# A change to a kernel

A Trainium2 kernel in Tile. Each change is traced through the code before it is run; then its result is given, and at the end why.

## The inputs

From the reference program:

~~~python
D_MODEL = 1024
BATCH = 1
SEQ = 512
DEPTH = 2
HEAD_DIM = 64
ATTN_WIDTH = D_MODEL // 2
CONV_WIDTH = D_MODEL - ATTN_WIDTH
N_ATTN_HEADS = ATTN_WIDTH // HEAD_DIM
N_CONV_GROUPS = CONV_WIDTH // HEAD_DIM
IN_PROJ_WIDTH = 3 * ATTN_WIDTH + 3 * CONV_WIDTH
CONV_K = 3
ROPE_DIM = HEAD_DIM // 4
ROPE_THETA = 500000.0
DILATED_BRANCHES = ((128, 1), (512, 4), (2048, 16))
FFN_HIDDEN = ((8 * D_MODEL // 3 + 255) // 256) * 256
RMS_EPS = 1e-6
NEG_INF = -1e30
kernel_name = "hybrid_dilated_attn_shortconv_encoder"
_drawn_inputs = setup_inputs
def setup_inputs(seed: int = 0) -> dict:
    key = jax.random.key(seed)
    ks = jax.random.split(key, 16)
    f32 = jnp.float32
    def gain(k, shape):
        return 1.0 + 0.02 * jax.random.normal(k, shape, f32)
    x = jax.random.normal(ks[0], (BATCH, SEQ, D_MODEL), f32)
    offsets = jax.random.randint(ks[1], (BATCH, 1), 0, 1024, dtype=jnp.int32)
    positions = (jnp.arange(SEQ, dtype=jnp.int32)[None, :] + offsets).astype(jnp.int32)
    return {
        "x": x,
        "positions": positions,
        "pre_mix_norm": gain(ks[2], (DEPTH, D_MODEL)),
        "w_in": jax.random.normal(ks[3], (DEPTH, D_MODEL, IN_PROJ_WIDTH), f32) * D_MODEL ** -0.5,
        "conv_w": jax.random.normal(ks[4], (DEPTH, CONV_K, CONV_WIDTH), f32) * CONV_K ** -0.5,
        "attn_out_norm": gain(ks[5], (DEPTH, ATTN_WIDTH)),
        "conv_out_norm": gain(ks[6], (DEPTH, CONV_WIDTH)),
        "w_out": jax.random.normal(ks[7], (DEPTH, D_MODEL, D_MODEL), f32) * D_MODEL ** -0.5,
        "post_mix_norm": gain(ks[8], (DEPTH, D_MODEL)),
        "pre_ffn_norm": gain(ks[9], (DEPTH, D_MODEL)),
        "w_gate_up": jax.random.normal(ks[10], (DEPTH, D_MODEL, 2 * FFN_HIDDEN), f32) * D_MODEL ** -0.5,
        "w_down": jax.random.normal(ks[11], (DEPTH, FFN_HIDDEN, D_MODEL), f32) * FFN_HIDDEN ** -0.5,
        "post_ffn_norm": gain(ks[12], (DEPTH, D_MODEL)),
    }
def setup_inputs(seed=0):
    import zlib
    import numpy as np
    out = dict(_drawn_inputs(seed))
    spreads = {}
    factors = {'attn_out_norm': 3.064, 'conv_out_norm': 3.359, 'post_ffn_norm': 3.426}
    for name, (base, spread) in spreads.items():
        noise = np.random.default_rng([zlib.crc32(name.encode()), seed]).standard_normal(out[name].shape)
        drawn = base * np.exp(spread * noise) if base else spread * noise
        out[name] = __import__('jax').numpy.asarray(drawn.astype(out[name].dtype))
    for name, factor in factors.items():
        out[name] = (out[name] * factor).astype(out[name].dtype)
    return out
~~~

## The kernel

This version passes the check below.

~~~python
from contextlib import ExitStack
import numpy as np
import concourse.bass as bass
import concourse.tile as tile
from concourse import mybir
from concourse._compat import with_exitstack
from concourse.masks import make_identity
F32 = mybir.dt.float32
F32R = mybir.dt.float32r
I32 = mybir.dt.int32
AF = mybir.ActivationFunctionType
ALU = mybir.AluOpType
PSUM = bass.MemoryType.PSUM
P = 128
S = 512
D = 1024
DEPTH = 2
NT = S // P
KT = D // P
FFN = 2816
MT = FFN // P
NCHUNK = 49
EPS = 1e-6
MAGIC = 12582912.0
C_ATT, C_CNV, C_TAP = 0, 4, 8
RAW_AHEAD, LOOK, WBUFS = 1, 3, 4
NDIRECT = 6
PACE = (1,)
def _pi_parts():
    two_pi = 2.0 * np.pi
    parts = []
    rest = two_pi
    for _ in range(2):
        m, e = np.frexp(rest)
        p = np.ldexp(np.floor(np.ldexp(m, 11)), int(e) - 11)
        parts.append(float(p))
        rest -= p
    parts.append(float(np.float32(rest)))
    return parts
@with_exitstack
def encoder(ctx: ExitStack, tc: tile.TileContext, x, pos, freqs, mask, cols, rows, w, out):
    nc = tc.nc
    cpool = ctx.enter_context(tc.tile_pool(name="cpool", bufs=1))
    sb = ctx.enter_context(tc.tile_pool(name="sb", bufs=1))
    ps = ctx.enter_context(tc.tile_pool(name="ps", bufs=1, space=PSUM))
    uid = [0]
    def nm(base):
        uid[0] += 1
        return f"{base}_{uid[0]}"
    def big(shape, dt=F32):
        return sb.tile(shape, dt, tag="big", bufs=12, name=nm("big"))
    def tmp(shape, dt=F32):
        return sb.tile(shape, dt, tag="tmp", bufs=4, name=nm("tmp"))
    def mid(shape, dt=F32):
        return sb.tile(shape, dt, tag="mid", bufs=3, name=nm("mid"))
    def small(n, dt=F32):
        return sb.tile([P, n], dt, tag="small", bufs=24, name=nm("small"))
    def bank(tag):
        return ps.tile([P, 512], F32, tag=tag, bufs={"acc": 4, "att": 3, "pv": 1}[tag], name=nm(tag))
    x_sb = []
    for t in range(NT):
        xt = cpool.tile([P, D], F32, tag=f"x{t}", name=f"x{t}")
        nc.sync.dma_start(xt, x[t * P:(t + 1) * P, :])
        x_sb.append(xt)
    def load_row(l, i):
        g = sb.tile([P, D], F32, tag="gain", bufs=2, name=nm("gain"))
        nc.scalar.dma_start(g, rows[l, i].partition_broadcast(P))
        return g
    gain0 = load_row(0, 0)
    ident = cpool.tile([P, P], F32, tag="ident", name="ident")
    make_identity(nc, ident)
    col_sb = cpool.tile([P, DEPTH, 20], F32, tag="cols", name="col_sb")
    nc.scalar.dma_start(col_sb, cols)
    pos_sb = cpool.tile([P, NT], I32, tag="pos", name="pos_sb")
    nc.scalar.dma_start(pos_sb, pos)
    frq_sb = cpool.tile([P, 8], F32, tag="frq", name="frq_sb")
    nc.scalar.dma_start(frq_sb, freqs.partition_broadcast(P))
    mask_sb = cpool.tile([P, 896], F32, tag="mask", name="mask_sb")
    nc.scalar.dma_start(mask_sb, mask)
    ones = cpool.tile([P, 2], F32, tag="ones", name="ones")
    nc.gpsimd.memset(ones, 1.0)
    raws = {}
    halves = {}
    def split_half(i):
        if i >= 2 * DEPTH * NCHUNK or i in halves:
            return
        n = i // 2
        for c in range(n, min(n + RAW_AHEAD, DEPTH * NCHUNK - 1) + 1):
            if c not in raws:
                raws[c] = sb.tile([P, 2048], F32, tag="raw", bufs=RAW_AHEAD + 1, name=nm("raw"))
                nc.sync.dma_start(raws[c], w[c])
        src = raws[n][:, (i % 2) * 1024:(i % 2) * 1024 + 1024]
        hi = sb.tile([P, 1024], F32R, tag="wh", bufs=WBUFS, name=nm("wh"))
        lo = sb.tile([P, 1024], F32R, tag="wl", bufs=WBUFS, name=nm("wl"))
        nc.scalar.copy(hi, src)
        nc.vector.tensor_sub(lo, src, hi.bitcast(F32))
        halves[i] = (hi, lo)
    def take(n, h, keep=None):
        i = 2 * n + h
        keep = i if keep is None else keep
        for k in range(i, min(i + LOOK, keep + WBUFS - 1) + 1):
            split_half(k)
        return halves[i]
    def mm3(o, sh, sl, mh, ml, start, stop):
        nc.tensor.matmul(o, sh, mh, start=start, stop=False)
        nc.tensor.matmul(o, sh, ml, start=False, stop=False)
        nc.tensor.matmul(o, sl, mh, start=False, stop=stop)
    def rsqrt_mean(s0, s1, n, k):
        v = small(k)
        if s1 is None:
            nc.vector.tensor_scalar(v, s0, n * EPS, None, op0=ALU.add)
        else:
            nc.vector.tensor_scalar(v, s0, s1, n * EPS, op0=ALU.add, op1=ALU.add)
        yi = small(k, I32)
        nc.vector.tensor_scalar(yi, v.bitcast(I32), 1, None, op0=ALU.logical_shift_right)
        y = small(k)
        nc.vector.tensor_scalar(y.bitcast(I32), yi, -1.0, float(0x5F3759DF), op0=ALU.mult, op1=ALU.add)
        for it in range(3):
            f = float(n) ** 0.5 if it == 2 else 1.0
            t = small(k)
            if k == 1:
                nc.vector.scalar_tensor_tensor(t, y, v, y, op0=ALU.mult, op1=ALU.mult)
            else:
                nc.vector.tensor_mul(t, y, y)
                nc.vector.tensor_mul(t, t, v)
            nc.vector.tensor_scalar(t, t, -0.5 * f, 1.5 * f, op0=ALU.mult, op1=ALU.add)
            y2 = small(k)
            nc.vector.tensor_mul(y2, y, t)
            y = y2
        return y
    def new_hT():
        return [[big([P, 4, S], F32R) for _ in range(2)] for _ in range(2)]
    def normed(t, gain):
        h = mid([P, D])
        ss = small(1)
        nc.scalar.activation(h, x_sb[t], AF.Square, accum_out=ss)
        r = rsqrt_mean(ss, None, D, 1)
        nc.vector.scalar_tensor_tensor(h, x_sb[t], r, gain, op0=ALU.mult, op1=ALU.mult)
        return h
    def transposed(t, h, hT, tag):
        for g in range(2):
            b = bank(tag)
            for k in range(4):
                nc.tensor.transpose(b[:, k * P:(k + 1) * P], h[:, (4 * g + k) * P:(4 * g + k + 1) * P], ident)
            b4 = b.rearrange("p (k t) -> p k t", k=4)
            hi = hT[0][g][:, :, t * P:(t + 1) * P]
            lo = hT[1][g][:, :, t * P:(t + 1) * P]
            nc.scalar.copy(hi, b4)
            nc.vector.tensor_sub(lo, b4, hi.bitcast(F32))
    def pair_part(n, accs, hT, c0, c1, step=None, keep=None):
        for kt in range(KT):
            hi, lo = take(n, kt // 4, keep)
            for m in range(2):
                b = (kt % 4) * 256 + m * P
                mm3(accs[m][:, c0:c1], hi[:, b:b + P], lo[:, b:b + P], hT[0][kt // 4][:, kt % 4, c0:c1],
                    hT[1][kt // 4][:, kt % 4, c0:c1], kt == 0, kt == KT - 1)
            if step is not None:
                step()
    def pair_full(n, hT, step=None):
        accs = [bank("acc"), bank("acc")]
        pair_part(n, accs, hT, 0, S, step)
        return accs
    def rotary_values():
        posf = small(NT)
        nc.vector.tensor_copy(posf, pos_sb)
        ang = cpool.tile([P, NT, 8], F32, tag="ang", name="ang")
        for t in range(NT):
            nc.vector.tensor_scalar(ang[:, t, :], frq_sb, posf[:, t:t + 1], None, op0=ALU.mult)
        a = ang.rearrange("p t f -> p (t f)")
        k = small(32)
        kc = small(32)
        nc.vector.tensor_scalar(k, a, float(1.0 / (2 * np.pi)), MAGIC, op0=ALU.mult, op1=ALU.add)
        nc.vector.tensor_scalar(k, k, -MAGIC, None, op0=ALU.add)
        nc.vector.tensor_scalar(kc, k, 1.0 / 2048.0, MAGIC, op0=ALU.mult, op1=ALU.add)
        nc.vector.tensor_scalar(kc, kc, -MAGIC, 2048.0, op0=ALU.add, op1=ALU.mult)
        nc.vector.tensor_sub(k, k, kc)
        parts = _pi_parts()
        for c in parts:
            for kk in (kc, k):
                nc.vector.scalar_tensor_tensor(a, kk, -c, a, op0=ALU.mult, op1=ALU.add)
        nc.vector.tensor_scalar(k, a, float(1.0 / (2 * np.pi)), MAGIC, op0=ALU.mult, op1=ALU.add)
        nc.vector.tensor_scalar(k, k, -MAGIC, None, op0=ALU.add)
        for c in parts:
            nc.vector.scalar_tensor_tensor(a, k, -c, a, op0=ALU.mult, op1=ALU.add)
        lim = 3.1415925
        nc.vector.tensor_scalar(a, a, lim, -lim, op0=ALU.min, op1=ALU.max)
        sn = cpool.tile([P, NT, 8], F32, tag="sn", name="sn")
        cs = cpool.tile([P, NT, 8], F32, tag="cs", name="cs")
        nc.scalar.activation(sn, ang, AF.Sin)
        nc.vector.scalar_tensor_tensor(a, a, -1.0, a, op0=ALU.mult, op1=ALU.max)
        nc.vector.tensor_scalar(a, a, -1.0, float(np.pi / 2), op0=ALU.mult, op1=ALU.add)
        nc.scalar.activation(cs, ang, AF.Sin)
        return cs, sn
    def rotary_tables(cs, sn):
        tabs = []
        for which in range(2):
            nat = mid([P, NT, P])
            nc.gpsimd.memset(nat, 1.0 - which)
            src = sn if which else cs
            for hd in range(2):
                lo8 = nat[:, :, hd * 64:hd * 64 + 8]
                hi8 = nat[:, :, hd * 64 + 8:hd * 64 + 16]
                if which:
                    nc.vector.tensor_scalar(lo8, src, -1.0, None, op0=ALU.mult)
                else:
                    nc.vector.tensor_copy(lo8, src)
                nc.vector.tensor_copy(hi8, src)
            b = bank("att")
            for t in range(NT):
                nc.tensor.transpose(b[:, t * P:(t + 1) * P], nat[:, t, :], ident)
            tab = cpool.tile([P, S], F32, tag=f"rot{which}", name=f"rot{which}")
            nc.scalar.copy(tab, b)
            tabs.append(tab)
        return tabs
    SWAP = [(i + 8) % 16 if i < 16 else i for i in range(32)]
    def rope_split(acc, tabs, hi, lo):
        a = tmp([P, S])
        s = tmp([P, S])
        nc.vector.tensor_mul(a, acc, tabs[0])
        nc.vector.stream_shuffle(s, acc, SWAP)
        nc.vector.tensor_mul(s, s, tabs[1])
        nc.vector.tensor_add(a, a, s)
        nc.scalar.copy(hi, a)
        nc.vector.tensor_sub(lo, a, hi.bitcast(F32))
    def finish_merged(src, idx, gcol, merged, kt, sq):
        hi = merged[kt // 2][:, kt % 2, 0, :]
        lo = merged[kt // 2][:, kt % 2, 1, :]
        nc.scalar.activation(hi, src, AF.Copy, scale=gcol)
        nc.vector.scalar_tensor_tensor(lo, src, gcol, hi.bitcast(F32), op0=ALU.mult, op1=ALU.subtract)
        if idx == 0:
            nc.scalar.activation(sq, src, AF.Square)
        else:
            t = tmp([P, S])
            nc.scalar.activation(t, src, AF.Square)
            nc.gpsimd.tensor_add(sq, sq, t)
    def attention(l, qks, V, merged, sq):
        state = {"tail": None}
        def scores(pair, qt, hd):
            r = slice(hd * 64, hd * 64 + 64)
            qk = qks[pair]
            q0 = qt * P
            sc = bank("att")
            mm3(sc, qk[r, 0, q0:q0 + P], qk[r, 1, q0:q0 + P], qk[r, 2, :], qk[r, 3, :], True, True)
            sm = tmp([P, S])
            mx = small(1)
            off = 384 - P * qt
            nc.vector.tensor_tensor_reduce(sm, sc, mask_sb[:, off:off + S], 1.0, -3e38,
                                           op0=ALU.add, op1=ALU.max, accum_out=mx)
            neg = small(1)
            nc.vector.tensor_scalar(neg, mx, -0.125, None, op0=ALU.mult)
            den = small(1)
            nc.scalar.activation(sm, sm, AF.Exp, bias=neg, scale=0.125, accum_out=den)
            rden = small(1)
            nc.vector.reciprocal(rden, den)
            nc.vector.tensor_scalar(sm, sm, rden, None, op0=ALU.mult)
            return sm
        def turned(sm, dst):
            tp = bank("att")
            for k in range(NT):
                nc.tensor.transpose(tp[:, k * P:(k + 1) * P], sm[:, k * P:(k + 1) * P], ident)
            nc.scalar.copy(dst, tp.rearrange("p (k q) -> p k q", k=NT))
        def weighted(pair, half, PT, o):
            for k in range(NT):
                for hd in range(2):
                    hc = (2 * pair + hd) * 64
                    nc.tensor.matmul(o[hd * 64:hd * 64 + 64, half * 256:half * 256 + 256],
                                     V[:, k, hc:hc + 64], PT[hd][:, k, :], start=k == 0, stop=k == NT - 1)
            if half == 1:
                finish_merged(o, pair, col_sb[:, l, C_ATT + pair:C_ATT + pair + 1], merged, pair, sq)
        waiting = []
        o = None
        for pair in range(4):
            for half in range(2):
                PT = None
                for qi in range(2):
                    for hd in range(2):
                        sm = scores(pair, 2 * half + qi, hd)
                        yield
                        if len(waiting) >= 1:
                            waiting.pop(0)()
                            yield
                        if PT is None:
                            PT = [mid([P, NT, 2 * P]) for _ in range(2)]
                            if half == 0:
                                o = bank("pv")
                        def stage(sm=sm, dst=PT[hd][:, :, qi * P:(qi + 1) * P], last=qi == 1 and hd == 1,
                                  a=(pair, half, PT, o)):
                            turned(sm, dst)
                            if last:
                                state["tail"] = a
                        waiting.append(stage)
                        if state["tail"] is not None and not (qi == 0 and hd == 0):
                            weighted(*state["tail"])
                            state["tail"] = None
                            yield
        while waiting:
            waiting.pop(0)()
            yield
        weighted(*state["tail"])
    def conv_tile(i, u, b, c, merged, l, sq):
        tap = col_sb[:, l, C_TAP + 3 * i:C_TAP + 3 * i + 3]
        z = tmp([P, S])
        nc.vector.tensor_mul(z, c, u)
        y = tmp([P, S])
        nc.vector.tensor_scalar(y, z, tap[:, 1:2], None, op0=ALU.mult)
        nc.vector.scalar_tensor_tensor(y[:, 1:], z[:, :S - 1], tap[:, 0:1], y[:, 1:], op0=ALU.mult, op1=ALU.add)
        nc.vector.scalar_tensor_tensor(y[:, :S - 1], z[:, 1:], tap[:, 2:3], y[:, :S - 1], op0=ALU.mult, op1=ALU.add)
        nc.vector.tensor_mul(y, y, b)
        finish_merged(y, i, col_sb[:, l, C_CNV + i:C_CNV + i + 1], merged, 4 + i, sq)
    def row_scales(sq, tag):
        b = bank(tag)
        for t in range(NT):
            nc.tensor.matmul(b[:, 2 * t:2 * t + 2], sq[:, t * P:(t + 1) * P], ones, start=True, stop=True)
        s = small(8)
        nc.vector.tensor_copy(s, b[:, 0:8])
        return rsqrt_mean(s, None, 512, 8)
    def in_proj_attention(l, hT, h, tables):
        base = l * NCHUNK
        V = big([P, NT, S])
        for t in range(NT):
            for i in (t, t + 1):
                if i < NT and h[i] is not None and (i == t or h[0] is None):
                    transposed(i, h[i], hT, "acc")
                    h[i] = None
            acc = bank("acc")
            for kt in range(KT):
                hi, lo = take(base + kt // 4, (kt % 4) // 2, 2 * base if t < NT - 1 else None)
                c = (kt % 2) * 512
                mm3(acc, hT[0][kt // 4][:, kt % 4, t * P:(t + 1) * P], hT[1][kt // 4][:, kt % 4, t * P:(t + 1) * P],
                    hi[:, c:c + 512], lo[:, c:c + 512], kt == 0, kt == KT - 1)
            nc.scalar.copy(V[:, t, :], acc)
        if tables is None:
            tables = rotary_tables(*rotary_values())
        qks = [None] * 4
        merged = [None] * 4
        sq_a = sb.tile([P, S], F32, tag="sqa", bufs=1, name=nm("sqa"))
        sq_c = sb.tile([P, S], F32, tag="sqc", bufs=1, name=nm("sqc"))
        att = attention(l, qks, V, merged, sq_a)
        count = [0]
        def advance():
            for _ in range(PACE[count[0] % len(PACE)]):
                next(att, None)
            count[0] += 1
        for j in range(4):
            if j == 1:
                merged[0:2] = [big([P, 2, 2, S], F32R) for _ in range(2)]
            seen = [0]
            def step():
                seen[0] += 1
                if j > 1 or (j == 1 and seen[0] > 4):
                    advance()
            accs = pair_full(base + 2 + j, hT, step)
            qk = big([P, 4, S], F32R)
            rope_split(accs[0], tables, qk[:, 0, :], qk[:, 1, :])
            rope_split(accs[1], tables, qk[:, 2, :], qk[:, 3, :])
            qks[j] = qk
        merged[2:4] = [big([P, 2, 2, S], F32R) for _ in range(2)]
        kinds = ["u", "c", "b"] * 4
        held = {}
        for n in range(6):
            accs = pair_full(base + 6 + n, hT, advance)
            for m in range(2):
                i, kind = divmod(2 * n + m, 3)
                kind = "ucb"[kind]
                if kind == "u":
                    t = sb.tile([P, S], F32, tag="u", bufs=2, name=nm("u"))
                    nc.scalar.copy(t, accs[m])
                    held["u", i] = t
                else:
                    held[kind, i] = accs[m]
                if kind == "b":
                    conv_tile(i, held["u", i], held["b", i], held["c", i], merged, l, sq_c)
        for _ in att:
            pass
        return merged, sq_a, sq_c, tables
    def out_proj(l, merged, sq_a, sq_c):
        base = l * NCHUNK + 12
        gpost = load_row(l, 1)
        gffn = load_row(l, 2)
        mix = [big([P, 2, D]) for _ in range(2)]
        ssq = [small(2) for _ in range(NT)]
        hT = None
        hs = [None] * NT
        def part(t, f, which, tag):
            acc = bank(tag)
            for k in range(4):
                kt = 4 * which + k
                hi, lo = take(base + 2 * f + which, k // 2, 2 * (base + 2 * f + (which if f == 0 else 0)) if t < NT - 1 else None)
                c = (k % 2) * 512
                st = merged[kt // 2]
                mm3(acc, st[:, kt % 2, 0, t * P:(t + 1) * P], st[:, kt % 2, 1, t * P:(t + 1) * P],
                    hi[:, c:c + 512], lo[:, c:c + 512], k == 0, k == 3)
            return acc
        a = [part(0, 0, 0, "acc"), part(1, 0, 0, "acc")]
        rs_a = row_scales(sq_a, "att")
        a += [part(t, 0, 0, "acc") for t in (2, 3)]
        rs_c = row_scales(sq_c, "att")
        def evac(t, f, a, c):
            m = mix[t // 2][:, t % 2, f * 512:f * 512 + 512]
            nc.scalar.activation(m, a, AF.Copy, scale=rs_a[:, 2 * t:2 * t + 1])
            nc.vector.scalar_tensor_tensor(m, c, rs_c[:, 2 * t:2 * t + 1], m, op0=ALU.mult, op1=ALU.add)
            j = tmp([P, S])
            nc.scalar.activation(j, m, AF.Square, accum_out=ssq[t][:, f:f + 1])
            nc.gpsimd.tensor_mul(m, m, gpost[:, f * 512:f * 512 + 512])
        for t in range(NT):
            evac(t, 0, a[t], part(t, 0, 1, "att"))
        hT = new_hT()
        for t in range(NT):
            a = part(t, 1, 0, "att")
            c = part(t, 1, 1, "att")
            if t >= 2:
                transposed(t - 2, hs[t - 2], hT, "acc")
            evac(t, 1, a, c)
            r = rsqrt_mean(ssq[t][:, 0:1], ssq[t][:, 1:2], D, 1)
            nc.vector.scalar_tensor_tensor(x_sb[t], mix[t // 2][:, t % 2, :], r, x_sb[t],
                                           op0=ALU.mult, op1=ALU.add)
            hs[t] = normed(t, gffn)
        return hT, hs
    def feed_forward(l, hT, hs):
        base = l * NCHUNK + 16
        gpost = load_row(l, 3)
        gnext = load_row(l + 1, 0) if l + 1 < DEPTH else None
        acth = [None] * (MT // 2)
        stage = {}
        def act_dst(m):
            if acth[m // 2] is None:
                acth[m // 2] = big([P, 2, 2, S], F32R)
            return acth[m // 2][:, m % 2, 0, :], acth[m // 2][:, m % 2, 1, :]
        def split(m, src):
            hi, lo = act_dst(m)
            nc.scalar.copy(hi, src)
            nc.vector.tensor_sub(lo, src, hi.bitcast(F32))
        def gated(m, accs):
            sg = tmp([P, S])
            nc.scalar.activation(sg, accs[0], AF.Silu)
            if m < NDIRECT:
                nc.vector.tensor_mul(sg, accs[1], sg)
                split(m, sg)
            else:
                q, i = divmod(m - NDIRECT, 4)
                if i == 0:
                    stage[q] = big([P, 4, S])
                nc.vector.tensor_mul(stage[q][:, i, :], accs[1], sg)
        g0 = [bank("acc"), bank("acc")]
        pair_part(base, g0, hT, 0, 256, keep=2 * base)
        transposed(2, hs[2], hT, "att")
        pair_part(base, g0, hT, 256, 384, keep=2 * base)
        g1 = [bank("acc"), bank("acc")]
        pair_part(base + 1, g1, hT, 0, 256, keep=2 * base)
        transposed(3, hs[3], hT, "att")
        pair_part(base, g0, hT, 384, 512)
        gated(0, g0)
        pair_part(base + 1, g1, hT, 256, 512)
        gated(1, g1)
        for m in range(2, MT):
            gated(m, pair_full(base + m, hT))
        dbase = l * NCHUNK + 38
        fx = [None, None]
        ssq = [small(2) for _ in range(NT)]
        hT = None
        hs = [None] * NT
        done = set()
        def down(f, m, t, acc, keep=None):
            if m >= NDIRECT and m not in done:
                q, i = divmod(m - NDIRECT, 4)
                split(m, stage[q][:, i, :])
            done.add(m)
            u = f * MT + m
            wh, wl = take(dbase + u // 4, (u % 4) // 2, keep)
            c = (u % 2) * 512
            hi, lo = act_dst(m)
            mm3(acc, hi[:, t * P:(t + 1) * P], lo[:, t * P:(t + 1) * P], wh[:, c:c + 512], wl[:, c:c + 512],
                m == 0, m == MT - 1)
        def evac(f, t, acc):
            j = tmp([P, S])
            nc.scalar.activation(j, acc, AF.Square, accum_out=ssq[t][:, f:f + 1])
            nc.vector.tensor_mul(fx[f][:, t, :], acc, gpost[:, f * 512:f * 512 + 512])
        for f in range(2):
            accs = [bank("acc") for _ in range(NT)] if f == 0 else [bank(g) for g in ("att", "att", "att", "pv")]
            fx[f] = big([P, NT, 512])
            tail = 4 if f == 0 else 8
            for m in range(MT - tail):
                if f == 0:
                    for k in range(m, min(m + 4, MT)):
                        if k >= NDIRECT and k not in done:
                            q, i = divmod(k - NDIRECT, 4)
                            split(k, stage[q][:, i, :])
                            done.add(k)
                for t in range(NT):
                    down(f, m, t, accs[t])
            if f == 1 and gnext is not None:
                hT = new_hT()
            for t in range(NT):
                for m in range(MT - tail, MT):
                    down(f, m, t, accs[t], 2 * dbase + (f * MT + MT - tail) // 2 if t < NT - 1 else None)
                if f == 1 and gnext is not None and t >= 2:
                    transposed(t - 2, hs[t - 2], hT, "acc")
                    hs[t - 2] = None
                evac(f, t, accs[t])
                if f == 1:
                    r = rsqrt_mean(ssq[t][:, 0:1], ssq[t][:, 1:2], D, 1)
                    for g in range(2):
                        xs = x_sb[t][:, g * 512:g * 512 + 512]
                        nc.vector.scalar_tensor_tensor(xs, fx[g][:, t, :], r, xs, op0=ALU.mult, op1=ALU.add)
                    if gnext is not None:
                        hs[t] = normed(t, gnext)
                    else:
                        nc.scalar.dma_start(out[t * P:(t + 1) * P, :], x_sb[t])
        return hT, hs
    with tc.manual_schedule(engines={mybir.EngineType.PE}):
        for i in range(LOOK):
            split_half(i)
        hs = [normed(t, gain0) for t in range(NT)]
        hT = new_hT()
        tables = None
        for l in range(DEPTH):
            merged, sq_a, sq_c, tables = in_proj_attention(l, hT, hs, tables)
            hT, hs = out_proj(l, merged, sq_a, sq_c)
            hT, hs = feed_forward(l, hT, hs)
def _weight_chunks(w_in, w_out, w_gate_up, w_down):
    out = np.empty((DEPTH * NCHUNK, P, 2048), np.float32)
    n = 0
    for l in range(DEPTH):
        wi = w_in[l].reshape(KT, P, 3072)
        def two(a, b):
            c = np.stack([wi[:, :, a:a + P], wi[:, :, b:b + P]], axis=2)
            return c.transpose(1, 0, 2, 3).reshape(P, 2048)
        chunks = []
        for c in range(2):
            chunks.append(wi[4 * c:4 * c + 4, :, 1024:1536].transpose(1, 0, 2).reshape(P, 2048))
        for j in range(4):
            chunks.append(two(j * P, 512 + j * P))
        order = []
        for i in range(4):
            order += [1536 + i * P, 2560 + i * P, 2048 + i * P]
        for k in range(6):
            chunks.append(two(order[2 * k], order[2 * k + 1]))
        wo = w_out[l].reshape(2, 4, P, 2, 512)
        for f in range(2):
            for c in range(2):
                chunks.append(wo[c, :, :, f, :].transpose(1, 0, 2).reshape(P, 2048))
        wg = w_gate_up[l].reshape(KT, P, 2, MT, P)
        for m in range(MT):
            chunks.append(wg[:, :, :, m, :].transpose(1, 0, 2, 3).reshape(P, 2048))
        wd = w_down[l].reshape(MT, P, 2, 512).transpose(2, 0, 1, 3).reshape(2 * MT, P, 512)
        for c in range(11):
            chunks.append(wd[4 * c:4 * c + 4].transpose(1, 0, 2).reshape(P, 2048))
        for c in chunks:
            out[n] = c
            n += 1
    return out
def _columns(attn_out_norm, conv_out_norm, conv_w):
    out = np.empty((P, DEPTH, 20), np.float32)
    for l in range(DEPTH):
        out[:, l, C_ATT:C_ATT + 4] = attn_out_norm[l].reshape(4, P).T
        out[:, l, C_CNV:C_CNV + 4] = conv_out_norm[l].reshape(4, P).T
        out[:, l, C_TAP:C_TAP + 12] = conv_w[l].reshape(3, 4, P).transpose(2, 1, 0).reshape(P, 12)
    return out
def _mask_table():
    d = np.arange(896)[None, :] - 384 - np.arange(P)[:, None]
    a = np.abs(d)
    c = (a <= 64).astype(int) + ((a <= 256) & (d % 4 == 0)) + (d % 16 == 0)
    t = np.full(d.shape, -1e30)
    t[c > 0] = 8.0 * np.log(c[c > 0])
    return t.astype(np.float32)
def kernel(**inputs):
    import concourse.bacc as _bacc
    from concourse.bass_utils import run_bass_kernel_spmd as _run
    a = {k: np.ascontiguousarray(np.asarray(v)) for k, v in inputs.items()}
    arrays = {
        "in_x": a["x"].reshape(S, D),
        "in_pos": np.ascontiguousarray(a["positions"].reshape(NT, P).T),
        "in_freqs": np.power(np.float32(500000.0), -np.arange(0, 16, 2, dtype=np.float32) / np.float32(16)),
        "in_mask": _mask_table(),
        "in_cols": _columns(a["attn_out_norm"], a["conv_out_norm"], a["conv_w"]),
        "in_rows": np.stack([a["pre_mix_norm"], a["post_mix_norm"], a["pre_ffn_norm"], a["post_ffn_norm"]], axis=1),
        "in_w": _weight_chunks(a["w_in"], a["w_out"], a["w_gate_up"], a["w_down"]),
    }
    nc = _bacc.Bacc("TRN2", target_bir_lowering=False, num_devices=1)
    args = [nc.dram_tensor(k, v.shape, mybir.dt.from_np(v.dtype), kind="ExternalInput").ap() for k, v in arrays.items()]
    args.append(nc.dram_tensor("out_0_dram", (S, D), F32, kind="ExternalOutput").ap())
    with tile.TileContext(nc, schedule_with_timeline_sim=True) as tc:
        encoder(tc, *args)
    r = _run(nc, [arrays], core_ids=[0])
    return r.results[0]["out_0_dram"].reshape(1, S, D)
~~~

## The check

Each version is built for the chip and then run in the instruction-level simulator with its race detector on. The run must end, and the outputs must be finite and agree with the reference within bounds. A version can fail by a data race, a semaphore race, a deadlock, NaN or inf, wrong values, a read of memory that it has not written, or a refusal by the build. The simulator fills memory that was never written with NaN and refuses most reads of bytes that still belong to an earlier tile. Tile gives a tile its slot at its first write; tiles of one tag take their slots in the order in which the code first writes them, while other ready work may be reordered; a deadlock over slots is found when the kernel is built. The race detector takes semaphore waits and drains, with what follows from them, as order. Queue order serves between TensorE's matmuls and transposes, except in the row-tile case below; on another engine it does not order a compute instruction's write after an earlier compute instruction's read, whatever the distance. It also counts as data races, when nothing orders them, two engines on one PSUM bank and 32-partition quadrant, reads included; two matmuls from different row tiles of one tiling mode into one bank and quadrant; and two Pool instructions in which different Q7 cores both read or both write the same 16 partitions, the cores being counted from each operand's start partition. A wait on an engine's compute instruction covers its earlier compute instructions. Most reads of SBUF or PSUM bytes last written under another tensor's name are refused, padding included.

## Change 1, to the kernel above

~~~diff
--- before.py
+++ after.py
@@ -24,8 +24,9 @@
 MAGIC = 12582912.0
 C_ATT, C_CNV, C_TAP = 0, 4, 8
 RAW_AHEAD, LOOK, WBUFS = 1, 3, 4
+POOL_CHUNKS = (2, 16, 17, 18, 48)
 NDIRECT = 6
-PACE = (1,)
+PACE = (1, 1, 2)
 def _pi_parts():
     two_pi = 2.0 * np.pi
     parts = []
@@ -58,15 +59,26 @@
     def bank(tag):
         return ps.tile([P, 512], F32, tag=tag, bufs={"acc": 4, "att": 3, "pv": 1}[tag], name=nm(tag))
     x_sb = []
+    raws = {}
+    def load_raw(c, pieces=1):
+        raws[c] = sb.tile([P, 2048], F32, tag="raw", bufs=RAW_AHEAD + 1, name=nm("raw"))
+        n = 2048 // pieces
+        for i in range(pieces):
+            nc.sync.dma_start(raws[c][:, i * n:i * n + n], w[c][:, i * n:i * n + n])
+            yield
+    tc.keep_in_program_order(nc.scalar.preload_act_table_set("natural_log_exp_and_others"))
+    g0_row = sb.tile([1, D], F32, tag="gain", bufs=2, name="g0_row")
+    nc.scalar.dma_start(g0_row, rows[0, 0:1])
+    loads = [load_raw(0, 2), load_raw(1, 2)]
     for t in range(NT):
         xt = cpool.tile([P, D], F32, tag=f"x{t}", name=f"x{t}")
         nc.sync.dma_start(xt, x[t * P:(t + 1) * P, :])
         x_sb.append(xt)
+        next(loads[t // 2])
     def load_row(l, i):
         g = sb.tile([P, D], F32, tag="gain", bufs=2, name=nm("gain"))
         nc.scalar.dma_start(g, rows[l, i].partition_broadcast(P))
         return g
-    gain0 = load_row(0, 0)
     ident = cpool.tile([P, P], F32, tag="ident", name="ident")
     make_identity(nc, ident)
     col_sb = cpool.tile([P, DEPTH, 20], F32, tag="cols", name="col_sb")
@@ -77,9 +89,16 @@
     nc.scalar.dma_start(frq_sb, freqs.partition_broadcast(P))
     mask_sb = cpool.tile([P, 896], F32, tag="mask", name="mask_sb")
     nc.scalar.dma_start(mask_sb, mask)
+    eps_sb = cpool.tile([P, 1], F32, tag="eps", name="eps_sb")
+    nc.gpsimd.memset(eps_sb, EPS)
     ones = cpool.tile([P, 2], F32, tag="ones", name="ones")
     nc.gpsimd.memset(ones, 1.0)
-    raws = {}
+    one_row = cpool.tile([1, P], F32, tag="one_row", name="one_row")
+    nc.gpsimd.memset(one_row, 1.0)
+    gain0 = [bank("att") for _ in range(2)]
+    def spread_gain():
+        for f in range(2):
+            nc.tensor.matmul(gain0[f], one_row, g0_row[:, f * 512:f * 512 + 512], start=True, stop=True)
     halves = {}
     def split_half(i):
         if i >= 2 * DEPTH * NCHUNK or i in halves:
@@ -87,13 +106,12 @@
         n = i // 2
         for c in range(n, min(n + RAW_AHEAD, DEPTH * NCHUNK - 1) + 1):
             if c not in raws:
-                raws[c] = sb.tile([P, 2048], F32, tag="raw", bufs=RAW_AHEAD + 1, name=nm("raw"))
-                nc.sync.dma_start(raws[c], w[c])
+                next(load_raw(c))
         src = raws[n][:, (i % 2) * 1024:(i % 2) * 1024 + 1024]
         hi = sb.tile([P, 1024], F32R, tag="wh", bufs=WBUFS, name=nm("wh"))
         lo = sb.tile([P, 1024], F32R, tag="wl", bufs=WBUFS, name=nm("wl"))
         nc.scalar.copy(hi, src)
-        nc.vector.tensor_sub(lo, src, hi.bitcast(F32))
+        (nc.gpsimd if n % NCHUNK in POOL_CHUNKS else nc.vector).tensor_sub(lo, src, hi.bitcast(F32))
         halves[i] = (hi, lo)
     def take(n, h, keep=None):
         i = 2 * n + h
@@ -105,37 +123,43 @@
         nc.tensor.matmul(o, sh, mh, start=start, stop=False)
         nc.tensor.matmul(o, sh, ml, start=False, stop=False)
         nc.tensor.matmul(o, sl, mh, start=False, stop=stop)
-    def rsqrt_mean(s0, s1, n, k):
+    def mean_part(s, n):
+        u = small(1)
+        v = small(1)
+        nc.vector.tensor_scalar(u, s, 1.0 / n, EPS, op0=ALU.mult, op1=ALU.add)
+        nc.vector.tensor_scalar(v, u, -0.5, None, op0=ALU.mult)
+        return u, v
+    def rsqrt_mean(s, n, k=1, part=None):
         v = small(k)
-        if s1 is None:
-            nc.vector.tensor_scalar(v, s0, n * EPS, None, op0=ALU.add)
+        y = small(k)
+        t = small(k)
+        u0, v0 = (eps_sb, -0.5 * EPS) if part is None else part
+        nc.scalar.activation(y, s, AF.Ln, scale=1.0 / n, bias=u0)
+        nc.vector.tensor_scalar(v, s, -0.5 / n, v0, op0=ALU.mult, op1=ALU.add)
+        nc.scalar.activation(y, y, AF.Exp, scale=-0.5)
+        r = small(k)
+        if k == 1:
+            nc.vector.scalar_tensor_tensor(t, y, v, y, op0=ALU.mult, op1=ALU.mult)
         else:
-            nc.vector.tensor_scalar(v, s0, s1, n * EPS, op0=ALU.add, op1=ALU.add)
-        yi = small(k, I32)
-        nc.vector.tensor_scalar(yi, v.bitcast(I32), 1, None, op0=ALU.logical_shift_right)
-        y = small(k)
-        nc.vector.tensor_scalar(y.bitcast(I32), yi, -1.0, float(0x5F3759DF), op0=ALU.mult, op1=ALU.add)
-        for it in range(3):
-            f = float(n) ** 0.5 if it == 2 else 1.0
-            t = small(k)
-            if k == 1:
-                nc.vector.scalar_tensor_tensor(t, y, v, y, op0=ALU.mult, op1=ALU.mult)
-            else:
-                nc.vector.tensor_mul(t, y, y)
-                nc.vector.tensor_mul(t, t, v)
-            nc.vector.tensor_scalar(t, t, -0.5 * f, 1.5 * f, op0=ALU.mult, op1=ALU.add)
-            y2 = small(k)
-            nc.vector.tensor_mul(y2, y, t)
-            y = y2
-        return y
+            nc.vector.tensor_mul(t, y, y)
+            nc.vector.tensor_mul(t, t, v)
+        nc.vector.scalar_tensor_tensor(r, t, 1.5, y, op0=ALU.add, op1=ALU.mult)
+        return r
+    def log_table():
+        tc.keep_in_program_order(nc.scalar.preload_act_table_set("natural_log_exp_and_others"))
     def new_hT():
         return [[big([P, 4, S], F32R) for _ in range(2)] for _ in range(2)]
     def normed(t, gain):
         h = mid([P, D])
         ss = small(1)
         nc.scalar.activation(h, x_sb[t], AF.Square, accum_out=ss)
-        r = rsqrt_mean(ss, None, D, 1)
-        nc.vector.scalar_tensor_tensor(h, x_sb[t], r, gain, op0=ALU.mult, op1=ALU.mult)
+        r = rsqrt_mean(ss, D)
+        if isinstance(gain, list):
+            for f in range(2):
+                c = slice(f * 512, f * 512 + 512)
+                nc.vector.scalar_tensor_tensor(h[:, c], x_sb[t][:, c], r, gain[f], op0=ALU.mult, op1=ALU.mult)
+        else:
+            nc.vector.scalar_tensor_tensor(h, x_sb[t], r, gain, op0=ALU.mult, op1=ALU.mult)
         return h
     def transposed(t, h, hT, tag):
         for g in range(2):
@@ -213,15 +237,22 @@
             tabs.append(tab)
         return tabs
     SWAP = [(i + 8) % 16 if i < 16 else i for i in range(32)]
-    def rope_split(acc, tabs, hi, lo):
-        a = tmp([P, S])
-        s = tmp([P, S])
-        nc.vector.tensor_mul(a, acc, tabs[0])
-        nc.vector.stream_shuffle(s, acc, SWAP)
-        nc.vector.tensor_mul(s, s, tabs[1])
-        nc.vector.tensor_add(a, a, s)
-        nc.scalar.copy(hi, a)
-        nc.vector.tensor_sub(lo, a, hi.bitcast(F32))
+    def rope_split(accs, tabs, qk):
+        rot = [tmp([P, S]) for _ in range(2)]
+        swp = [tmp([P, S]) for _ in range(2)]
+        for i in range(2):
+            nc.vector.tensor_mul(rot[i], accs[i], tabs[0])
+            yield
+            nc.vector.stream_shuffle(swp[i], accs[i], SWAP)
+            yield
+        for i in range(2):
+            nc.vector.tensor_mul(swp[i], swp[i], tabs[1])
+            yield
+            nc.vector.tensor_add(rot[i], rot[i], swp[i])
+            nc.scalar.copy(qk[:, 2 * i, :], rot[i])
+            yield
+            nc.vector.tensor_sub(qk[:, 2 * i + 1, :], rot[i], qk[:, 2 * i, :].bitcast(F32))
+            yield
     def finish_merged(src, idx, gcol, merged, kt, sq):
         hi = merged[kt // 2][:, kt % 2, 0, :]
         lo = merged[kt // 2][:, kt % 2, 1, :]
@@ -233,6 +264,14 @@
             t = tmp([P, S])
             nc.scalar.activation(t, src, AF.Square)
             nc.gpsimd.tensor_add(sq, sq, t)
+    background = []
+    def run_background(n=None):
+        while background and n != 0:
+            try:
+                next(background[0])
+                n = None if n is None else n - 1
+            except StopIteration:
+                background.pop(0)
     def attention(l, qks, V, merged, sq):
         state = {"tail": None}
         def scores(pair, qt, hd):
@@ -301,11 +340,16 @@
         tap = col_sb[:, l, C_TAP + 3 * i:C_TAP + 3 * i + 3]
         z = tmp([P, S])
         nc.vector.tensor_mul(z, c, u)
+        yield
         y = tmp([P, S])
         nc.vector.tensor_scalar(y, z, tap[:, 1:2], None, op0=ALU.mult)
+        yield
         nc.vector.scalar_tensor_tensor(y[:, 1:], z[:, :S - 1], tap[:, 0:1], y[:, 1:], op0=ALU.mult, op1=ALU.add)
+        yield
         nc.vector.scalar_tensor_tensor(y[:, :S - 1], z[:, 1:], tap[:, 2:3], y[:, :S - 1], op0=ALU.mult, op1=ALU.add)
+        yield
         nc.vector.tensor_mul(y, y, b)
+        yield
         finish_merged(y, i, col_sb[:, l, C_CNV + i:C_CNV + i + 1], merged, 4 + i, sq)
     def row_scales(sq, tag):
         b = bank(tag)
@@ -313,24 +357,33 @@
             nc.tensor.matmul(b[:, 2 * t:2 * t + 2], sq[:, t * P:(t + 1) * P], ones, start=True, stop=True)
         s = small(8)
         nc.vector.tensor_copy(s, b[:, 0:8])
-        return rsqrt_mean(s, None, 512, 8)
+        return rsqrt_mean(s, 512, 8)
     def in_proj_attention(l, hT, h, tables):
         base = l * NCHUNK
         V = big([P, NT, S])
-        for t in range(NT):
-            for i in (t, t + 1):
-                if i < NT and h[i] is not None and (i == t or h[0] is None):
-                    transposed(i, h[i], hT, "acc")
-                    h[i] = None
-            acc = bank("acc")
-            for kt in range(KT):
-                hi, lo = take(base + kt // 4, (kt % 4) // 2, 2 * base if t < NT - 1 else None)
+        accs = [None] * NT
+        def values(t, g):
+            if accs[t] is None:
+                accs[t] = bank("acc")
+            for kt in range(4 * g, 4 * g + 4):
+                hi, lo = take(base + g, (kt % 4) // 2, 2 * base if t < NT - 1 else None)
                 c = (kt % 2) * 512
-                mm3(acc, hT[0][kt // 4][:, kt % 4, t * P:(t + 1) * P], hT[1][kt // 4][:, kt % 4, t * P:(t + 1) * P],
+                mm3(accs[t], hT[0][g][:, kt % 4, t * P:(t + 1) * P], hT[1][g][:, kt % 4, t * P:(t + 1) * P],
                     hi[:, c:c + 512], lo[:, c:c + 512], kt == 0, kt == KT - 1)
-            nc.scalar.copy(V[:, t, :], acc)
+            if g == 1:
+                nc.scalar.copy(V[:, t, :], accs[t])
+        if h[0] is not None:
+            order = ["T0", (0, 0), "T1", (1, 0), (0, 1), (1, 1), "T2", (2, 0), (2, 1), "T3", (3, 0), (3, 1)]
+        else:
+            order = [(0, 0), (0, 1), "T2", (1, 0), (1, 1), "T3", (2, 0), (2, 1), (3, 0), (3, 1)]
+        for o in order:
+            if isinstance(o, str):
+                transposed(int(o[1]), h[int(o[1])], hT, "acc")
+            else:
+                values(*o)
         if tables is None:
             tables = rotary_tables(*rotary_values())
+            log_table()
         qks = [None] * 4
         merged = [None] * 4
         sq_a = sb.tile([P, S], F32, tag="sqa", bufs=1, name=nm("sqa"))
@@ -340,6 +393,7 @@
         def advance():
             for _ in range(PACE[count[0] % len(PACE)]):
                 next(att, None)
+            run_background(2)
             count[0] += 1
         for j in range(4):
             if j == 1:
@@ -347,12 +401,13 @@
             seen = [0]
             def step():
                 seen[0] += 1
-                if j > 1 or (j == 1 and seen[0] > 4):
+                if j > 1 or (j == 1 and seen[0] > 6):
                     advance()
+                elif j == 1:
+                    run_background(2)
             accs = pair_full(base + 2 + j, hT, step)
             qk = big([P, 4, S], F32R)
-            rope_split(accs[0], tables, qk[:, 0, :], qk[:, 1, :])
-            rope_split(accs[1], tables, qk[:, 2, :], qk[:, 3, :])
+            background.append(rope_split(accs, tables, qk))
             qks[j] = qk
         merged[2:4] = [big([P, 2, 2, S], F32R) for _ in range(2)]
         kinds = ["u", "c", "b"] * 4
@@ -363,15 +418,16 @@
                 i, kind = divmod(2 * n + m, 3)
                 kind = "ucb"[kind]
                 if kind == "u":
-                    t = sb.tile([P, S], F32, tag="u", bufs=2, name=nm("u"))
+                    t = sb.tile([P, S], F32, tag="u", bufs=1, name=nm("u"))
                     nc.scalar.copy(t, accs[m])
                     held["u", i] = t
                 else:
                     held[kind, i] = accs[m]
                 if kind == "b":
-                    conv_tile(i, held["u", i], held["b", i], held["c", i], merged, l, sq_c)
+                    background.append(conv_tile(i, held["u", i], held["b", i], held["c", i], merged, l, sq_c))
         for _ in att:
             pass
+        run_background()
         return merged, sq_a, sq_c, tables
     def out_proj(l, merged, sq_a, sq_c):
         base = l * NCHUNK + 12
@@ -379,6 +435,7 @@
         gffn = load_row(l, 2)
         mix = [big([P, 2, D]) for _ in range(2)]
         ssq = [small(2) for _ in range(NT)]
+        part0 = [None] * NT
         hT = None
         hs = [None] * NT
         def part(t, f, which, tag):
@@ -404,6 +461,7 @@
             nc.gpsimd.tensor_mul(m, m, gpost[:, f * 512:f * 512 + 512])
         for t in range(NT):
             evac(t, 0, a[t], part(t, 0, 1, "att"))
+            part0[t] = mean_part(ssq[t][:, 0:1], D)
         hT = new_hT()
         for t in range(NT):
             a = part(t, 1, 0, "att")
@@ -411,7 +469,7 @@
             if t >= 2:
                 transposed(t - 2, hs[t - 2], hT, "acc")
             evac(t, 1, a, c)
-            r = rsqrt_mean(ssq[t][:, 0:1], ssq[t][:, 1:2], D, 1)
+            r = rsqrt_mean(ssq[t][:, 1:2], D, part=part0[t])
             nc.vector.scalar_tensor_tensor(x_sb[t], mix[t // 2][:, t % 2, :], r, x_sb[t],
                                            op0=ALU.mult, op1=ALU.add)
             hs[t] = normed(t, gffn)
@@ -442,13 +500,12 @@
                     stage[q] = big([P, 4, S])
                 nc.vector.tensor_mul(stage[q][:, i, :], accs[1], sg)
         g0 = [bank("acc"), bank("acc")]
+        g1 = [bank("acc"), bank("acc")]
         pair_part(base, g0, hT, 0, 256, keep=2 * base)
         transposed(2, hs[2], hT, "att")
-        pair_part(base, g0, hT, 256, 384, keep=2 * base)
-        g1 = [bank("acc"), bank("acc")]
         pair_part(base + 1, g1, hT, 0, 256, keep=2 * base)
         transposed(3, hs[3], hT, "att")
-        pair_part(base, g0, hT, 384, 512)
+        pair_part(base, g0, hT, 256, 512)
         gated(0, g0)
         pair_part(base + 1, g1, hT, 256, 512)
         gated(1, g1)
@@ -457,6 +514,7 @@
         dbase = l * NCHUNK + 38
         fx = [None, None]
         ssq = [small(2) for _ in range(NT)]
+        part0 = [None] * NT
         hT = None
         hs = [None] * NT
         done = set()
@@ -475,6 +533,7 @@
             j = tmp([P, S])
             nc.scalar.activation(j, acc, AF.Square, accum_out=ssq[t][:, f:f + 1])
             nc.vector.tensor_mul(fx[f][:, t, :], acc, gpost[:, f * 512:f * 512 + 512])
+        log_table()
         for f in range(2):
             accs = [bank("acc") for _ in range(NT)] if f == 0 else [bank(g) for g in ("att", "att", "att", "pv")]
             fx[f] = big([P, NT, 512])
@@ -497,8 +556,10 @@
                     transposed(t - 2, hs[t - 2], hT, "acc")
                     hs[t - 2] = None
                 evac(f, t, accs[t])
-                if f == 1:
-                    r = rsqrt_mean(ssq[t][:, 0:1], ssq[t][:, 1:2], D, 1)
+                if f == 0:
+                    part0[t] = mean_part(ssq[t][:, 0:1], D)
+                else:
+                    r = rsqrt_mean(ssq[t][:, 1:2], D, part=part0[t])
                     for g in range(2):
                         xs = x_sb[t][:, g * 512:g * 512 + 512]
                         nc.vector.scalar_tensor_tensor(xs, fx[g][:, t, :], r, xs, op0=ALU.mult, op1=ALU.add)
@@ -508,6 +569,7 @@
                         nc.scalar.dma_start(out[t * P:(t + 1) * P, :], x_sb[t])
         return hT, hs
     with tc.manual_schedule(engines={mybir.EngineType.PE}):
+        spread_gain()
         for i in range(LOOK):
             split_half(i)
         hs = [normed(t, gain0) for t in range(NT)]
~~~

### Trace

1. Hunks in order.
- `POOL_CHUNKS` is added and `PACE` becomes (1,1,2).
- `load_raw` is added as a generator; a table preload; `g0_row` [1,D] in tag "gain"; raw chunks 0 and 1 load in halves.
- `eps_sb`, `one_row`; `gain0` is two "att" banks filled by `spread_gain`.
- `split_half` sends some `lo` subtractions to GpSimd.
- `rsqrt_mean` uses Ln, Exp and one Newton step; `mean_part` is added.
- `normed` reads PSUM gains.
- `rope_split` and `conv_tile` become generators run from `background`.
- V is built in a new order, on "acc".
- Attention starts at `seen[0] > 6`; tag "u" drops to one slot.
- `part0` in `out_proj` and `feed_forward`; `g0`/`g1` reordered.

2. Loads. `next(loads[t // 2])` runs at t=0,1 for chunk 0 and t=2,3 for chunk 1. Each call issues one 1024-column DMA, so both chunks are whole. `next(load_raw(c))` issues its single DMA before the yield.

3. Operands. The Trainium skill, "PSUM — Partial Sum Buffer", states that GpSimd cannot touch PSUM and that a VectorE instruction takes at most one PSUM tensor input. The GpSimd `tensor_sub` has `src`, `hi` and `lo` in SBUF, all from partition 0. Whether GpSimd may write float32r, the Trainium skill does not say. In `normed` only `gain[f]` is PSUM. `spread_gain` writes [128,512] fp32, one bank each, from `one_row` and `g0_row`, both written earlier.

4. `rsqrt_mean`. y = exp(-0.5·ln(s/n+u0)), v = -0.5·(s/n+u0), r = (y²v+1.5)·y, a Newton step. `mean_part` gives u = s0/n+EPS and v = -0.5u, so the totals match the old two-sum form.

5. Does the reordered `g0` accumulation survive? The zero region of a start matmul is the whole bank. Columns 0:256 finish all eight kt before 256:512 starts, so only bits are cleared and the finished data stays. Halves 2·base..2·base+3 stay within `keep + WBUFS - 1` until the calls without `keep`; the last two calls read halves in rising order, so "wh" slots free in time.

6. V order on "acc" (4 slots). Layer 0: T0 takes two banks, `accs[0]` one, T1 two, `accs[1]` one. At most two accumulators and two transpose banks are live, which is four. `values(t, g)` always follows the transposes of tile t.

7. When does rope run against attention? A `rope_split` generator has 4+6 = 10 yields; each step runs two. Rope 0 is appended after j=0. In j=1, steps 1–5 run all ten, so `qks[0]` is written before the first `advance()` at step 7. Rope j≥1 is appended after loop j and takes five steps.

8. Attention pace. With `PACE` the cumulative `next` count after k advances is 1,2,4,5,6,8,…, four per three advances. Yields in the generator: pair 0 half 0 gives 1+2+2+3 = 8. The tail is set by the pop in the next half's first iteration and is run in its second, so later halves give 2+3+2+2 = 9. In the first half `state["tail"]` is still None, so the count there is 1+2+2+2 = 7, not 8. Pair 0 takes nexts 1–16, pair 1 starts at 17, pair 2 at 35, pair 3 at 53.

9. Advances: j=1 has 1–2, j=2 has 3–10, j=3 has 11–18, n=0 has 19–26. Next 17 falls at advance 13 (12 gives 16); rope 1 ends at advance 7. Next 35 falls at advance 27 (26 gives 34); rope 2 ends at 15. Next 53 falls at advance 40; rope 3 ends at 23. Every `qk` read comes after its writes.

10. Does "tmp" (4 slots) survive the interleave? Rope 1 is written among attention steps. First-write order from advance 1:
- adv1: sm1 (next 1).
- adv2: next 2 writes sm2. The code after the first yield finds `waiting` empty, appends stage 1 and goes on to `scores`.
- adv3, two nexts: next 3 pops stage 1, `turned(sm1)`; next 4 appends stage 2 and writes sm3. Background: `rot[0]` mul, `swp[0]` shuffle.
Live after adv3: sm2, sm3, rot0, swp0, which is four; sm1 was freed by its transposes.
- adv4: next 5 is `turned(sm2)`, freeing a slot. Background: `rot[1]` takes it, then `swp[1]` needs another. Live: sm3, rot0, swp0, rot1, and swp1 is the fifth.

11. What frees a slot for `swp[1]`? sm3 is released by `turned(sm3)` on TensorE. adv5: next 6 writes sm4 through `tensor_tensor_reduce`, after `swp[1]` in tag order. adv6: next 7 is `turned(sm3)`. It needs sm3 complete (written at adv3), an "att" bank and the TensorE instructions ahead of it in the fixed `manual_schedule` order.

12. Those instructions are the j=2 matmuls and the scores for sm4. Loop j=2 uses two "acc" banks; rope 1 holds `accs[0]`, `accs[1]` of j=1; rope 0's are free. Four slots suffice. The weight splits do not use "tmp". "att" banks (3): sc4 is held, since its reader waits for a tmp slot; tp for sm2 is freed by its copy; `turned(sm3)` gets a bank. So sm3 frees and `swp[1]` proceeds. Separately, the `swp[0]` mul and add are ready work and free `swp[0]` once VectorE is reordered around the blocked write. Only PE is listed as manually scheduled, so the stall resolves and sm4 gets a slot.

13. Conv tiles and "u" with one slot. n=0: u0 copied, c0 held. n=1: b0 appends conv 0, then at once m=1 is u1: `nc.scalar.copy(t, accs[m])` into a new "u" tile. Conv 0's read `tensor_mul(z, c, u)` is traced later, at advance 35. The u1 copy must wait for u0's release, which includes that read. The read needs a tmp slot for `z`, in tag order after the sm of advance 35. Those scores sit on TensorE after kt=0 of n=2.

14. Which "acc" banks does n=2 need? Live at its start: c0 (read by `z`), b0 (read by the last conv mul), u1's accumulator (read by the blocked copy). One slot is free; n=2 kt=0 writes `accs[0]` and `accs[1]`, so two are needed before `step()`. The second needs c0, b0 or u1's bank released, and all three hang on `z`.

15. Is `z` bound behind TensorE? After advance 34 (count index 33, pace 1) the total is 45; advance 35 runs next 46. Pair 2 half 0 covers 35–43. Half 1: 44 scores, 45 pop, 46 scores of the second iteration. So next 46 writes a new sm tmp tile before `z` in code order. Its `sc` matmuls follow the n=2 kt=0 matmuls on the fixed TensorE queue. Cycle: `z` after sm (tag order) → sm needs `sc` → `sc` after `accs[1]` matmul → needs an "acc" slot → needs `z`. The slot count: u0's bank is freed by its copy, leaving c0, b0, u1acc and `accs[0]` to fill all four. No reordering breaks this, since first writes of a tag keep code order.

16. Remaining places. `part0` holds 8 "small" tiles plus 4 `ssq` of 24, leaving room. "gain" frees `g0_row` after `spread_gain`. SBUF shrinks by 2 KiB from "u".

17. Weighing. The slot cycle of steps 13–15 rests on the printed order and on next 46 being a scores step; it holds on every schedule and should be found at build. The GpSimd float32r write is a lesser, unknown risk of refusal. The forecast is a deadlock over "acc", "u" and "tmp" slots.

Verdict before the run: it deadlocks (chance of passing: 17 in 100).

### Result

The version deadlocked.

~~~text
DeadlockException: Deadlock detected!
Tile gain_548_2362 (needed by I-2363, InstDMACopy from kernel.py::80) is waiting for a slot of tag 'gain' of pool 'sb' (bufs=2); all of that tag's slots are held by gain_428_1890, gain_429_1892.
Tile u_299_1323 (needed by I-1324, InstTensorCopy from kernel.py::422) is waiting for a slot of tag 'u' of pool 'sb' (bufs=1); all of that tag's slots are held by u_252_1145.
Tile acc_301_1326 (needed by I-1334, InstMatmult from kernel.py::123) is waiting for a slot of tag 'acc' of pool 'ps' (bufs=4); all of that tag's slots are held by acc_211_974, acc_253_1147, acc_254_1148, acc_300_1325.
Tile wh_323_1417 (needed by I-1419, InstTensorCopy from kernel.py::113) is waiting for a slot of tag 'wh' of pool 'sb' (bufs=4); all of that tag's slots are held by wh_236_1066, wh_255_1149, wh_282_1249, wh_302_1327.
Tile raw_371_1603 (needed by I-1604, InstDMACopy from kernel.py::67) is waiting for a slot of tag 'raw' of pool 'sb' (bufs=2); all of that tag's slots are held by raw_281_1247, raw_322_1415.
If the tiles on a line above must be live at the same time, raise bufs= for their tag or give some of them another tag.
  line 644, in kernel: with tile.TileContext(nc, schedule_with_timeline_sim=True) as tc:
~~~

## Trying a fix

Steps 13 to 15 found it. `u_299` waits on `u_252`, the one slot. `acc_301` waits on `acc_211` (c0), `acc_253` (b0), `acc_254` (u1's source) and `acc_300`. The trigger is `bufs=1`; a second "u" slot lets the u1 copy free `acc_254` before conv 0 reads u0.

~~~diff
--- before.py
+++ after.py
@@ -419,5 +419,5 @@
                 kind = "ucb"[kind]
                 if kind == "u":
-                    t = sb.tile([P, S], F32, tag="u", bufs=1, name=nm("u"))
+                    t = sb.tile([P, S], F32, tag="u", bufs=2, name=nm("u"))
                     nc.scalar.copy(t, accs[m])
                     held["u", i] = t
~~~

At n=2 only c0 and b0 then hold "acc" slots, leaving two. Conv 0 is traced within three steps, and n=4 repeats the pattern with u3 after u2. SBUF adds up to about 206 KiB per partition against about 208 usable, so it should fit. The weaker points are the "tmp" order, where at most two `sm` tiles wait for TensorE beside `z` and `y`, and faults in the changed normalisation that the deadlock hid. Chance of passing: 85 in 100.

The patched version was refused by the build.

~~~text
ValueError: Not enough space for pool "sb" with 183 kb per partition, max_allocated=0 in MemoryType.SB. There was 182.6875 kb per partition left
  Pool allocated at kernel.py:45
  line 645, in kernel: encoder(tc, *args)
~~~

### A second try, on top of the first

The first try's slot cure was not tested: its space total fell short, so the build refused the patch before scheduling. Pool "sb" now needs "183 kb", with 182.6875 left. The count agrees: 96 KiB for "big", 32 for "wh" and "wl", 16 for "raw", 12 for "mid", 8 each for "tmp" and "gain", 4 for "u", 4 for "sqa" and "sqc", and 24 "small" slots of 128 bytes, set by `small(32)`, 3 KiB. The shortage is 320 bytes. Change 1 itself took 512 bytes from `cpool` with `one_row`, which only `spread_gain` reads, at the head of the TensorE order. A repair can give those bytes back while keeping both "u" slots. `one_row` can live in a "u" slot, since it is dead long before the first u copy; fewer "small" slots would risk a new wait.

~~~diff
--- before.py
+++ after.py
@@ -94,5 +94,5 @@
     ones = cpool.tile([P, 2], F32, tag="ones", name="ones")
     nc.gpsimd.memset(ones, 1.0)
-    one_row = cpool.tile([1, P], F32, tag="one_row", name="one_row")
+    one_row = sb.tile([1, P], F32, tag="u", bufs=2, name="one_row")
     nc.gpsimd.memset(one_row, 1.0)
     gain0 = [bank("att") for _ in range(2)]
~~~

The move returns 512 bytes to `cpool`'s side, so 183.1875 KiB remain for a pool of 183, and "u" stays 2 KiB per slot because its size is the largest tile's. `one_row` is released after two matmuls that wait only for its memset and `g0_row`, so it cannot block a u copy. Still untested are the two-slot schedule, the "tmp" and "big" order under the new pace, and the new normalisation's values. Chance of passing: 84 in 100.

The patched version passed the check.

The run confirms that two "u" slots remove the slot cycle and that the moved `one_row` makes the pools fit; the patched version was not run on a chip. It cures the fault and adds no excess order. It gives up the one-slot "u", while the deferred `conv_tile` stays. The first try's "about 206 KiB per partition" counted too little: "sb" alone takes 183 KiB, with "small" slots of 128 bytes.

## Why change 1 failed

Two rules on how Tile hands out space decide the deadlock and the refused first try, one each. A slot is free only after its tile's last use, so a reader deferred behind matmuls on a fixed TensorE queue must not hold what those matmuls need. Here the reader is the multiply that writes `z`: first writes of tag "tmp" keep code order, so `z` comes after a scores tile whose matmuls follow those of n=2 kt=0. Before the change, `conv_tile` ran at once, before the next u copy, and "u" had two slots. The second rule is that every pool reserves each tag's slots at the size of its largest tile, used or not; the one-slot "u" had made room for the new constants.

On a chip. The build stops while the instructions are being ordered, so no program exists and nothing reaches a chip.

The trace in hindsight. The forecast was right. Steps 13 to 15 decided it. The counts hold: 45 nexts after advance 34, and next 46 is a scores step. Step 8 first gives 8 yields for the first half and itself corrects this to 7. Step 12's second ground rests on the rule that other ready work may be reordered; its first ground is enough without it for `swp[1]`, but not for sm4, and the first message stops later, in n=2. Step 17's "tmp" slots are not short: that tag enters the cycle by the order of its first writes. The lesser risk of steps 3 and 17, the GpSimd float32r write, is settled for the check: the patched version keeps it and passes. Step 16 counts the 2 KiB saved on "u" but not the new `cpool` tiles, so it gives no warning that restoring the slot would overfill SBUF.

To carry over. When a change defers a consumer or cuts a tag's `bufs`, list the tiles and PSUM banks still held where the next group of matmuls starts. Then check whether their releasing read is ordered behind those matmuls. Before giving a slot back, add up every pool at its real slot sizes, since the change may have spent the bytes elsewhere.
